# A change to a kernel

A Trainium2 kernel in raw Bass. Each change is traced through the code before it is run; then its result is given, and at the end why.

## The inputs

From the reference program:

~~~python
D_MODEL = 1024
BATCH = 1
SEQ = 512
DEPTH = 2
HEAD_DIM = 64
N_HEADS_TOTAL = D_MODEL // HEAD_DIM
N_HEADS_A = N_HEADS_TOTAL // 4
N_HEADS_B = N_HEADS_TOTAL // 4
N_HEADS_C = N_HEADS_TOTAL // 2
N_KV_C = N_HEADS_C // 4
N_IDX_HEADS = 4
IDX_DIM = HEAD_DIM
TOPK_MAX = 256
WINDOW = 128
BLOCK = 128
ROPE_THETA = 10000.0
NORM_EPS = 1e-6
MIX_WIDTH = N_HEADS_TOTAL * HEAD_DIM
D_FF = -(-8 * D_MODEL // (3 * 256)) * 256
_COLS = (N_HEADS_A * HEAD_DIM, HEAD_DIM, HEAD_DIM,
         N_IDX_HEADS * IDX_DIM, IDX_DIM, N_IDX_HEADS,
         N_HEADS_B * HEAD_DIM, N_HEADS_B * HEAD_DIM, N_HEADS_B * HEAD_DIM,
         N_HEADS_C * HEAD_DIM, N_KV_C * HEAD_DIM, N_KV_C * HEAD_DIM)
IN_COLS = sum(_COLS)
CHUNK = 64
Q_BLOCK = 128
RMS_EPS = 1e-6
SUBLN_EPS = 1e-5
D_MIX = D_MODEL
D_FF_2 = 4 * D_MODEL
DA_WIDTH = D_MIX // 4
DA_V = 64
DA_HEADS = DA_WIDTH // DA_V
DA_QK = DA_V // 2
MLA_WIDTH = D_MIX // 4
MLA_V = 64
MLA_HEADS = MLA_WIDTH // MLA_V
MLA_NOPE = 64
def setup_inputs(seed=0):
    out = dict(first_inputs(seed))
    for name, value in second_inputs(seed + 1).items():
        if name != "x":
            out[name + "_2"] = value
    return out
def setup_inputs(seed=0):
    import zlib
    import numpy as np
    out = dict(_drawn_inputs(seed))
    spreads = {}
    factors = {'ln1': 3.907,
     'ln2': 6.288,
     'qn_a': 8.0,
     'kn_a': 8.0,
     'qn_c': 8.0,
     'kn_c': 8.0,
     'sinks': 22.199,
     'g_out': 5.52,
     'norm_g_2': 16.191,
     'diff_lambda_2': 8.0,
     'diff_subln_g_2': 200.0,
     'mla_q_norm_g_2': 64.0,
     'mla_kv_norm_g_2': 60.127,
     'conv_b_2': 60.176,
     'ssm_norm_g_2': 64.0,
     'b_ada_2': 3.57,
     'a_log_2': 2.69,
     'd_skip_2': 64.0}
    for name, (base, spread) in spreads.items():
        noise = np.random.default_rng([zlib.crc32(name.encode()), seed]).standard_normal(out[name].shape)
        drawn = base * np.exp(spread * noise) if base else spread * noise
        out[name] = jnp.asarray(drawn.astype(out[name].dtype))
    for name, factor in factors.items():
        out[name] = (out[name] * factor).astype(out[name].dtype)
    return out
~~~

## The kernel

This version passes the check below. Parts that the changes do not touch are left out, as marked.

~~~python
import math
from contextlib import ExitStack
import numpy as np
import concourse.bass as bass
from concourse import mybir
F32 = mybir.dt.float32
I32 = mybir.dt.int32
ALU = mybir.AluOpType
ACT = mybir.ActivationFunctionType
AX = mybir.AxisListType
P = 128
SEQ = 512
D = 1024
DEPTH = 2
KT = D // P
QT = SEQ // P
HD = 64
# ... lines 18 to 27 left out
PIECE = 256
PIECES = 6 * D // PIECE
LAYERS = 2 * DEPTH
# ... lines 31 to 44 left out
SIDES = (slice(0, HALF), slice(HALF, SEQ))
X_DVE, X_POOL = (0, 1, 3, 4, 6), (2, 5, 7)
# ... lines 47 to 56 stand in the diff
C_N = C_MISC + 16
def constants():
    c = np.zeros((P, C_N), np.float32)
    i = np.arange(P)
    c[:, C_IDENT:C_IDENT + P] = np.eye(P)
# ... lines 62 to 70 left out
    c[:, C_STRICTNEG:C_STRICTNEG + P] = np.where(i[:, None] < i[None, :], 0, NEG)
    c[:, C_CAUSALNEG:C_CAUSALNEG + P] = np.where(i[None, :] <= i[:, None], 0, NEG)
    c[:, C_BAND:C_BAND + P] = np.where(i[None, :] > i[:, None], 0, NEG)
    c[:, C_BAND + P:C_BAND + 2 * P] = np.where(i[None, :] <= i[:, None], 0, NEG)
    for m in range(16):
        c[64 + m + 16, C_ROTM + 64 + m] = -1
        c[64 + m, C_ROTM + 64 + m + 16] = 1
    c[:, C_DELTA:C_DELTA + P] = np.eye(P)
    c[:, C_CHUNK + SEQ - P:C_CHUNK + SEQ] = np.where(i[None, :] // 64 <= i[:, None] // 64, 0, NEG)
    inv = (1.0 / (np.float32(10000.0) ** (np.arange(0, HD, 2, dtype=np.float32) / np.float32(HD)))).astype(np.float32)
    ang = np.arange(SEQ, dtype=np.float32)[None, :] * inv[i % 32][:, None]
    c[:, C_COS:C_COS + SEQ] = np.cos(ang)
# ... lines 83 to 89 stand in the diff
    for l in range(DEPTH):
        m[:, 2 + l] = 0.8 - 0.6 * np.exp(-0.3 * l)
    inv2 = (1.0 / (np.float32(10000.0) ** (np.arange(0, 32, 2, dtype=np.float32) / np.float32(32)))).astype(np.float32)
    m[64:96, 4] = inv2[np.arange(32) % 16]
    return c
class Signal:
    def __init__(self, sem, per, base=0):
        self.sem, self.per, self.base, self.seen = sem, per, base, 0
    def up(self):
        self.seen += 1
        return self.sem, 1
    def now(self):
        return self.sem, self.base + self.seen
    def after(self, l, k):
        return self.sem, l * self.per + (self.base + k)
    def check(self, times):
        assert self.seen == times * self.per, (self.sem, self.seen, self.per)
class Chain:
    def __init__(self, sem):
        self.sem, self.n = sem, 0
    def up(self):
        self.n += 1
        return self.sem, 1
    def last(self):
        return self.sem, self.n
class Banks:
    def __init__(self, full, free, base):
        self.full, self.free, self.uses = full, free, list(base)
        self.where, self.turn = {}, {}
    def add(self, job, group):
        t = self.turn.get(group, 0)
        self.turn[group] = t + 1
# ... lines 122 to 131 left out
    def ready(self, l, job):
        b, n = self.where[(l,) + job]
        return self.full[b], n + 1
    def taken(self, l, job):
        b, n = self.where[(l,) + job]
        return self.free[b], n + 1
# ... lines 138 to 150 left out
    kind, h, nh, i = group
# ... lines 152 to 221 left out
def ffn_slabs(blk):
    out = []
    for u in FFN1 if blk == 1 else FFN2:
        if slab_of(blk, u) not in out:
# ... lines 226 to 245 stand in the diff
    return o
def order1(l):
# ... lines 248 to 276 left out
    mods = []
# ... lines 278 to 304 left out
        for st in steps:
# ... lines 306 to 314 left out
def jobs1(st):
    kind = st[0]
# ... lines 317 to 330 left out
    if kind in ("sc", "idx"):
# ... lines 332 to 338 left out
    if kind in ("pss", "rope", "ot", "bot"):
        return [(st, SMALL)]
    if kind in ("mg", "mp"):
        return [(st, SIDE if st[1] < MOD_FIRST else SMALL)]
# ... lines 343 to 349 stand in the diff
V2_N = W_LAM + 128
V_LN1, V_LN2, V_QNA, V_KNA, V_QNC, V_KNC, V_SINK, V_GOUT, V1_N = 0, 8, 16, 17, 18, 19, 20, 28, 36
S_C = 0
S_BIAS = S_C + 2 * KT
S_V1 = S_BIAS + LAYERS * 6 * KT
S_V2 = S_V1 + DEPTH * V1_N
S_N = S_V2 + DEPTH * V2_N
# ... lines 357 to 371 left out
    return next(k for k, t in enumerate(TURNS2) if t >= g)
# ... lines 373 to 394 left out
def order2(l):
# ... lines 396 to 409 left out
    for h in range(10):
# ... lines 411 to 416 left out
        if 0 <= h - 2 < 8:
            scans.append([("yo", h - 2)])
# ... lines 419 to 437 left out
    o += ffn_steps(FFN2, 1, l < DEPTH - 1, sums)
# ... lines 439 to 444 stand in the diff
         ("mix", 0): ("mv", 3), ("aqk", 0): ("proj", 17)}
# ... lines 446 to 455 left out
def jobs2(st):
    kind = st[0]
# ... lines 458 to 467 left out
    if kind in ("xd", "G"):
# ... lines 469 to 471 left out
    if kind in ("cqss", "kvss", "kr", "mqr", "dtt"):
        return [(st, OUT + SMALL)]
    if kind in ("sn", "ot"):
# ... lines 475 to 478 left out
        return [(st + (j,), TURN[j:j + 1]) for j in range(len(chunks_of(GROUPS2[st[1]])))]
# ... lines 480 to 486 stand in the diff
def pieces_behind(blk):
    out, q = {}, 0
    slabs = ffn_slabs(blk)
    for n, key in enumerate(slabs):
        out[key] = list(range(q, min(4 * n, 2 * PIECES)))
        q = min(4 * n, 2 * PIECES)
    assert q == 2 * PIECES
# ... lines 494 to 497 left out
for _l in range(DEPTH):
    for _key in ([("mod", s) for s in range(MOD_FIRST)] if _l == 0 else []) + SLABS1:
        ALL_SLABS.append((1, _l) + _key)
        if _l == 0 and _key == ("qb", 0):
            ALL_SLABS += [(1, 0, "mod", s) for s in range(MOD_FIRST, MOD_SLABS)]
for _l in range(DEPTH):
    ALL_SLABS += [(2, _l) + _key for _key in SLABS2]
class Slabs:
    def __init__(self, block, landed):
        self.landed, self.block = landed, block
        self.at = {key: (n % RING, 16 * (n // RING + 1)) for n, key in enumerate(ALL_SLABS)}
    def slot(self, l, key):
        return self.at[(self.block, l) + key][0]
    def ready(self, l, key):
        slot, count = self.at[(self.block, l) + key]
        return self.landed[slot], count
def build(nc, A, out):
    ctx = ExitStack()
    with ctx:
        def sb(name, shape, dt=F32):
            return ctx.enter_context(nc.sbuf_tensor(name, shape, dt))
        def sem(name):
            return ctx.enter_context(nc.semaphore(name))
        cst = sb("cst", [P, C_N])
# ... lines 522 to 529 left out
        sqb = sb("sqb", [P, 2, SEQ])
# ... lines 531 to 535 left out
        modN = sb("modN", [P, 6 * KT])
# ... lines 537 to 539 left out
        bias4 = small[:, S_BIAS:S_BIAS + LAYERS * 6 * KT].rearrange("p (l j) -> p l j", l=LAYERS)
        vall1 = small[:, S_V1:S_V1 + DEPTH * V1_N].rearrange("p (l j) -> p l j", l=DEPTH)
        vall2 = small[:, S_V2:S_V2 + DEPTH * V2_N].rearrange("p (l j) -> p l j", l=DEPTH)
        modT = sb("modT", [P, 6 * KT])
        c4 = sb("c4", [P, LAYERS, KT])
# ... lines 545 to 556 left out
        bank = [ctx.enter_context(nc.psum_tensor(f"bank{i}", [P, SEQ], F32)) for i in range(8)]
        stage = [sel[:, 2 * j:2 * j + 2, :].rearrange("p (k a) n -> p k (a n)", k=1).rearrange(
# ... lines 559 to 564 stand in the diff
        flat_vt = VT[:, :, :].rearrange("p a b -> p (a b)")
        turned = [quarters(flat_vt[:, 0:1024], 4), quarters(flat_vt[:, 1024:2048], 4),
# ... lines 567 to 602 left out
        ones = cst[:, C_ONES:C_ONES + P]
# ... lines 604 to 634 left out
        full = [sem(f"bank_full{i}") for i in range(8)]
        free = [sem(f"bank_free{i}") for i in range(8)]
        landed = [sem(f"slab_landed{i}") for i in range(RING)]
        held = sem("held")
        cst_in, small_in, ident_in = sem("cst_in"), sem("small_in"), sem("ident_in")
        cz_clear, cz_ready = sem("cz_clear"), sem("cz_ready")
        mod_row = sem("mod_row")
        mod_rest = sem("mod_rest")
        x_in = sem("x_in")
        out_done = sem("out_done")
        pos_ready = sem("pos_ready")
        c_exp, c_ready = sem("c_exp"), sem("c_ready")
        x_turned, out_ready = sem("x_turned"), (sem("out_ready0"), sem("out_ready1"))
        pool_order = Chain(sem("pool_order"))
        dve_order, act_order = Chain(sem("dve_order")), Chain(sem("act_order"))
        def sig(name, per, base=0):
            return Signal(sem(name), per, base)
        s1 = dict(
# ... lines 653 to 665 left out
            sx=sig("slab_sums", len(FFN1)), ud=sig("chunk_done", len(OPEN1)), ht=sig("h_turned", 16),
            gd=sig("gate_done", FT1), ut=sig("hidden_turned", FT1 // 2),
# ... lines 668 to 673 stand in the diff
        ml2 = [Signal(s, 16 * PIECES, 16 * PIECES * DEPTH) for s in mland]
        bk1 = plan_banks(STEPS1, jobs1, full, free, [1] * 8)
        sl1, sl2 = Slabs(1, landed), Slabs(2, landed)
        block = ctx.enter_context(nc.Block())
        bk2 = plan_banks(STEPS2, jobs2, full, free, bk1.uses)
# ... lines 679 to 700 left out
        pos_in = sem("pos_in")
        @block.sync
        def _(sp):
            sp.dma_start(small[:, :], A["small"]).then_inc(small_in, 16)
            sp.dma_start(cst[:, 0:2 * P], A["consts"][:, 0:2 * P]).then_inc(ident_in, 16)
# ... lines 706 to 711 left out
            for n, (blk, l, kind, s) in enumerate(ALL_SLABS):
# ... lines 713 to 717 left out
                if n == RING - 1:
                    sp.dma_start(cst[:, 2 * P:C_N], A["consts"][:, 2 * P:C_N]).then_inc(cst_in, 16)
                if blk == 1:
                    for p in BEHIND1.get((kind, s), ()):
                        if p == 0:
                            sp.wait_ge(*bk1.ready(l, ("wo", 1, 0, 0)))
                        if p >= 2:
                            sp.wait_ge(*ma1.after(l, p - 1))
                        piece(l, p)
                elif l < DEPTH - 1:
                    for p in BEHIND2.get((kind, s), ()):
                        if p == 0:
                            sp.wait_ge(*bk2.ready(l, ("wo", 1, 0, 0)))
                        if p >= 2:
                            sp.wait_ge(*ma2.after(l, p - 1))
# ... lines 733 to 739 left out
        def _(pool):
# ... lines 741 to 767 left out
            for l in range(DEPTH):
                for st in STEPS1[l]:
                    kind = st[0]
                    if kind == "pss":
# ... lines 772 to 776 left out
                        pool.wait_ge(*s1["pa"].now())
                    elif kind == "rope":
                        n = st[1]
                        pool.wait_ge(*bk1.ready(l, st))
                        pool.tensor_tensor(PT[:, n, :], PT[:, n, :], cst[:, C_COS:C_COS + SEQ], ALU.mult).then_inc(
# ... lines 782 to 798 left out
                if l == 0:
                    pool.wait_ge(mod_rest, 1)
                    pool.dma_start(posi[64:96, :], A["positions_2"].broadcast_to([32, SEQ])).then_inc(pos_in, 16)
            total = tmp[:, 0, :]
            def add_squares(l, w, n):
                c = SIDES[w] if w < 2 else slice(0, SEQ)
                pool.wait_ge(*s2["psq"].after(l, NS2 + KT * w + n + 1))
                if n > 1:
                    pool.wait_ge(*s2["sa"].now())
# ... lines 808 to 830 left out
        def _(pe):
# ... lines 832 to 838 left out
            def gemm(dst, lhs, rhs, n, ready=None):
                for k in range(n):
                    if ready:
# ... lines 842 to 852 stand in the diff
                b11, b21, b22, f1, (f2, f3, f4) = moving(blk, u)
                kp = chunk((HALF1, HALF2)[blk - 1], u)[1]
                into = [bank[bk.bank(l, product(u, j))] for j in range(4)]
# ... lines 856 to 863 left out
                pe.wait_ge(*landed_at)
                if first:
                    pe.wait_ge(*bk.before(l, product(u, 0)))
                mm = part(0, 0, a11, b11, first, last, left_at)
                if last:
                    mm.then_inc(full[bk.bank(l, product(u, 0))], 1)
                if first:
                    pe.wait_ge(*bk.before(l, product(u, 3)))
                part(3, 0, a12, b21, first, False)
                pe.wait_ge(*sums_at)
                if first:
                    pe.wait_ge(*bk.before(l, product(u, 1)))
                part(1, 0, e2, f2, first, False)
                mm = part(1, HALF, a21, f3, False, last)
                if last:
                    mm.then_inc(full[bk.bank(l, product(u, 1))], 1)
                if first:
                    pe.wait_ge(*bk.before(l, product(u, 2)))
                part(2, 0, e1, f1, first, False)
                mm = part(2, HALF, a22, f4, False, last)
                if last:
                    mm.then_inc(full[bk.bank(l, product(u, 2))], 1)
                mm = part(3, HALF, e4, b22, False, last)
                if last:
                    mm.then_inc(full[bk.bank(l, product(u, 3))], 1)
                else:
                    mm.then_inc(*s["ud"].up())
            def first_pair(blk, l, rest):
                bk, s, sl = (bk1, s1, sl1) if blk == 1 else (bk2, s2, sl2)
# ... lines 893 to 912 left out
                for n, u in enumerate(units):
                    pe.wait_ge(*bk.before(l, product(u, 1)))
                    part(n, 1, HALF, w[n][2], f3, False, lambda k: s["ht"].after(l, k + 1))
                for n, u in enumerate(units):
                    pe.wait_ge(*bk.before(l, product(u, 2)))
# ... lines 918 to 924 left out
            for l in range(DEPTH):
                for st in STEPS1[l]:
# ... lines 927 to 929 left out
                            pe.wait_ge(*bk1.before(l, job))
                    home = bk1.bank(l, st) if bk1.has(l, st) else None
# ... lines 932 to 938 stand in the diff
                        left = None
# ... lines 940 to 948 left out
                    elif kind == "mg":
# ... lines 950 to 952 left out
                        for k in range(KT):
                            r = 32 * (k % 4)
                            mm = pe.matmul(dst[r:r + 32, :], cz[:, k, :], w8[:, k, :], start=(k < 4), stop=(k >= 4),
                                           tile_position=(0, r))
                        mm.then_inc(*done)
                    elif kind == "mp":
# ... lines 959 to 963 left out
                        mm.then_inc(*done)
                    elif kind == "ns":
# ... lines 966 to 969 left out
                        mm.then_inc(*done)
# ... lines 971 to 985 left out
                    elif kind == "projv":
# ... lines 987 to 989 left out
                        gemm(dst[:, 0:V_N], lambda k: hT[:, k, P * i:P * i + P], lambda k: w8[:, k, 0:V_N],
                             KT).then_inc(*done)
                    elif kind == "pss":
                        pe.wait_ge(*s1["psq"].after(l, normed_at[st[1]] + 1))
                        pe.matmul(dst[:, :], bd64, sqb[:, normed_at[st[1]] % 2, :], start=True,
                                  stop=True).then_inc(*done)
                    elif kind == "rope":
# ... lines 997 to 1001 left out
                        pe.matmul(dst[:, :], cst[:, C_ROT64:C_ROT64 + P], PT[:, n, :], start=True,
                                  stop=True).then_inc(*done)
# ... lines 1004 to 1034 left out
                    elif kind == "bpv":
# ... lines 1036 to 1043 left out
                        mm.then_inc(*done)
                    elif kind == "bot":
# ... lines 1046 to 1049 left out
                        mm.then_inc(*done)
                    elif kind == "sc":
# ... lines 1052 to 1057 left out
                        for h in range(h0, h0 + nh):
                            p = slice(HD * (h % 2), HD * (h % 2) + HD)
                            b = bk1.bank(l, st + (("even", "odd")[h % 2],))
                            at = n * ((h - h0) // 2)
# ... lines 1062 to 1077 left out
                    elif kind == "pv":
# ... lines 1079 to 1090 left out
                        mm.then_inc(*done)
                    elif kind == "ot":
# ... lines 1093 to 1096 left out
                        mm.then_inc(*done)
                    elif kind == "wo":
# ... lines 1099 to 1108 left out
                        gemm(dst[:, c], lambda k: w4[:, k, P * n:P * n + P],
                             lambda k: (OC if s == 0 else hT)[:, k, c], 4).then_inc(*done)
            for l in range(DEPTH):
                for st in STEPS2[l]:
# ... lines 1113 to 1115 left out
                            pe.wait_ge(*bk2.before(l, job))
                    home = bk2.bank(l, st) if bk2.has(l, st) else None
# ... lines 1118 to 1124 stand in the diff
                        left = None
                        if u[0] == "dn" and u[2] == 0:
# ... lines 1127 to 1134 left out
                    elif kind == "ns":
                        c, q = (SIDES[st[2]], KT * (1 + st[2])) if st[1] else (slice(0, SEQ), 0)
                        for k in range(KT):
                            pe.wait_ge(*s2["sq"].after(l, q + k + 1))
                            mm = pe.matmul(dst[:, c], ones, hT[:, k, c], start=(k == 0), stop=(k == KT - 1))
                        mm.then_inc(*done)
                    elif kind in ("pj", "proj"):
# ... lines 1142 to 1148 left out
                        if n == 3:
                            pe.sem_inc(held, 1)
                            gemm(dst[64:96, :], lambda k: w[:, k, c:c + 32], lambda k: hT[:, k, :],
                                 KT).then_inc(*done)
# ... lines 1153 to 1162 left out
                    elif kind == "projv":
# ... lines 1164 to 1166 left out
                        gemm(dst[:, 0:264], lambda k: hT[:, k, P * i:P * i + P], lambda k: w8[:, k, 0:264],
                             KT).then_inc(*done)
                    elif kind in ("cqss", "kvss", "sn"):
                        q = [n for n, (job, _) in enumerate(SUMS2) if job == st]
                        for k in q:
                            pe.wait_ge(*s2["psq"].after(l, k + 1))
                            mm = pe.matmul(dst[:, :], ones, sqb[:, k % 2, :], start=(k == q[0]), stop=(k == q[-1]))
                            mm.then_inc(*(done if k == q[-1] else s2["sqr"].up()))
                    elif kind in ("kr", "mqr"):
# ... lines 1176 to 1178 left out
                        pe.matmul(dst[64:96, :], cst[64:96, C_ROTM + 64:C_ROTM + 96], U[64:96, t, :], start=True,
                                  stop=True).then_inc(*done)
                    elif kind in ("mq", "mk", "mv"):
                        base = ring[:, sl2.slot(l, ("mix", 0)), :]
                        pe.wait_ge(*sl2.ready(l, ("mix", 0)))
                        if kind == "mq":
# ... lines 1185 to 1187 left out
                            gemm(dst[0:96, :], lambda k: w[:, k, 96 * h:96 * h + 96], lambda k: U[:, CQ + k, :],
                                 2).then_inc(*done)
                        elif kind == "mk":
                            h = st[1]
                            pe.wait_ge(*s2["hn"].after(l, 3))
                            pe.matmul(dst[0:64, :], base[:, 768 + P * h:768 + P * h + 64], U[:, CKV, :],
                                      start=True, stop=True).then_inc(*done)
                        else:
# ... lines 1196 to 1198 left out
                            pe.matmul(dst[:, 0:256].rearrange("p (h c) -> p h c", h=4),
                                      U[:, CKV, P * i:P * i + P], v, start=True, stop=True).then_inc(*done)
                    elif kind == "dtt":
# ... lines 1202 to 1204 left out
                        mm.then_inc(*done)
                    elif kind == "sc":
# ... lines 1207 to 1210 left out
                        if c == "m":
                            pe.wait_ge(*s2["mr"].after(l, 5))
                            pe.wait_ge(*bk2.taken(l, ("mk", 3)))
                            for hh in range(nh):
                                b = banks[hh % 2]
                                at = n * (hh // 2)
# ... lines 1217 to 1247 left out
                    elif kind == "pv":
# ... lines 1249 to 1260 left out
                        mm.then_inc(*done)
                    elif kind == "ot":
# ... lines 1263 to 1267 left out
                        mm.then_inc(*done)
                    elif kind == "xd":
# ... lines 1270 to 1272 left out
                        mm.then_inc(*done)
                    elif kind == "G":
                        _, g, s = st
                        p = slice(64 * g, 64 * g + 64)
                        pe.matmul(dst[:, P * s:SEQ], U[p, BC, P * s:P * s + P], U[p, CC, P * s:SEQ], start=True,
                                  stop=True).then_inc(*done)
                    elif kind == "da":
# ... lines 1280 to 1284 left out
                        pe.matmul(dst[:, :], cst[0:8, C_SELH + P * h:C_SELH + P * h + P], dtf[:, :], start=True,
                                  stop=True).then_inc(*done)
                    elif kind == "y":
# ... lines 1288 to 1293 left out
                        mm.then_inc(*done)
                    elif kind == "wo":
# ... lines 1296 to 1306 left out
                        gemm(dst[:, c], lambda k: w4[:, k, P * n:P * n + P], lambda k: right[k][:, c], 4).then_inc(*done)
                    elif kind == "post":
                        w, c = (2, slice(0, SEQ)) if st[1] else (st[2], SIDES[st[2]])
                        pe.wait_ge(*s2["sa"].after(l, (KT - 1) * (w + 1)))
                        pe.matmul(dst[:, c], ones, tmp[:, 0, c], start=True, stop=True).then_inc(*done)
            for half in range(2):
                for t in range(4):
                    pe.wait_ge(*x_ready(DEPTH - 1, 4 * half + t))
                for i in range(QT):
                    b = 2 * i + half
                    pe.wait_ge(free[b], final[b])
# ... lines 1318 to 1321 left out
        def _(act):
            def first_product(bk, sets, l, u):
                n = sets.index(u[:3])
                act.wait_ge(*bk.ready(l, product(u, 0)))
                if n >= 2:
                    act.wait_ge(*bk.taken(l, ("p",) + sets[n - 2] + (3,)))
                b = bk.bank(l, product(u, 0))
                act.activation(first[n % 2], bank[b][:, 0:HALF], ACT.Copy).then_inc(free[b], 1)
# ... lines 1330 to 1333 left out
            for l in range(DEPTH):
                act.preload_act_table_set("natural_log_exp_and_others")
                act.sem_clear(act_order.sem)
                act_order.n = 0
                for st in STEPS1[l]:
# ... lines 1339 to 1359 left out
                    elif kind == "nh":
# ... lines 1361 to 1366 left out
                        for n, k in enumerate(ORDER[w]):
                            act.wait_ge(*s1["xn"].after(l, q + n + 1))
                            act.activation(hT[:, k, c], hT[:, k, c], ACT.Identity,
                                           bias=modT[:, 24 * w + k:24 * w + k + 1],
# ... lines 1371 to 1392 left out
                    elif kind == "pss":
# ... lines 1394 to 1398 left out
                        act.activation(nw[:, k % 2, :], src[:, :], ACT.Identity,
                                       bias=cst[:, C_MISC + 5:C_MISC + 6], scale=-0.5 / HD).then_inc(
# ... lines 1401 to 1438 left out
                    elif kind == "bpv":
# ... lines 1440 to 1445 left out
                        at = sqb[:, h // 2, :].rearrange("p (j d) -> p j d", j=4)[:, :, HD * (h % 2):HD * (h % 2) + HD]
# ... lines 1447 to 1526 left out
            for l in range(DEPTH):
                act.preload_act_table_set("natural_log_exp_and_others")
                act.sem_clear(act_order.sem)
                act_order.n = 0
                def squares(q, src):
# ... lines 1532 to 1543 left out
                    act.activation(sqb[:, q % 2, c], src, ACT.Square).then_inc(*s2["psq"].up())
                def root(job, r, scale, e, done, c=slice(0, SEQ)):
                    act.wait_ge(*bk2.ready(l, job))
                    b = bk2.bank(l, job)
                    act.activation(rb[:, r, c], bank[b][:, c], ACT.Ln, bias=e, scale=scale).then_inc(free[b], 1)
                    act.wait_ge(*bk2.taken(l, job))
                    act.activation(rb[:, r, c], rb[:, r, c], ACT.Exp, scale=-0.5).then_inc(*done)
                for st in STEPS2[l]:
# ... lines 1552 to 1559 left out
                    elif kind == "nq":
                        for k in range(KT):
                            act.wait_ge(*(x_ready(l - 1, k) if l else s1["xd"].after(DEPTH - 1, k // 2 + 1)))
# ... lines 1563 to 1570 left out
                    elif kind == "nh":
# ... lines 1572 to 1575 left out
                        for n, k in enumerate(ORDER[w]):
                            act.wait_ge(*s2["xn"].after(l, q + n + 1))
                            act.activation(hT[:, k, c], hT[:, k, c], ACT.Identity,
                                           bias=modT[:, 24 * w + k:24 * w + k + 1],
# ... lines 1580 to 1603 left out
                    elif kind == "dt":
# ... lines 1605 to 1607 left out
                        act.activation(dtu[:, :, :], dtu[:, :, :], ACT.Ln, bias=ones[:, 0:1]).then_inc(
# ... lines 1609 to 1636 left out
                    elif kind == "tp":
# ... lines 1638 to 1640 left out
                        for part, (a, z) in enumerate(chunks_of(GROUPS2[g])):
                            job = st + (part,)
                            act.wait_ge(*bk2.ready(l, job))
                            act.activation(rowT[g % 2][:, P * a:P * z], bank[bk2.bank(l, job)][:, 0:P * (z - a)],
                                           ACT.Copy).then_inc(free[bk2.bank(l, job)], 1)
# ... lines 1646 to 1706 left out
                    elif kind == "ys":
                        w, n = st[1:3]
                        if w == 0:
                            s = st[3]
                            act.wait_ge(*s2["wd"].after(l, KT * s + n + 1))
# ... lines 1712 to 1717 stand in the diff
                        act.wait_ge(*s2["psq"].after(l, NS2 + 2 * KT + n + 1))
                        act.activation(y_tile(n), y_tile(n), ACT.Copy, scale=modG[:, 1, n:n + 1]).then_inc(*s2["yg"].up())
# ... lines 1720 to 1737 left out
        def _(dve):
            def link(ins):
                ins.then_inc(*dve_order.up())
                dve.wait_ge(*dve_order.last())
            for t in range(KT):
                dve.wait_ge(full[t], 1)
                dve.tensor_copy(xT[:, t, :], bank[t][:, :]).then_inc(free[t], 1)
            dve.wait_ge(c_exp, 1)
            link(dve.tensor_scalar(csc[:, :, :], csc[:, :, :], 1.0, None, ALU.add))
# ... lines 1747 to 1756 stand in the diff
                    if j == 0:
                        ins = dve.tensor_scalar(a, w[:, k, :], c[:, j:j + 1], None, ALU.mult)
                    else:
                        ins = dve.scalar_tensor_tensor(a, w[:, k, :], c[:, j:j + 1], a, ALU.mult, ALU.add)
                    if k < KT // 2 - 1:
# ... lines 1762 to 1767 stand in the diff
                link(dve.tensor_tensor(b12, b12, b11, ALU.subtract))
                link(dve.tensor_tensor(t[0], b22, b12, ALU.subtract))
                dve.tensor_tensor(t[2], b21, t[0], ALU.subtract).then_inc(*ready)
            def turn_first(l, s):
                lo, hi = hT[:, 0:4, :], hT[:, 4:8, :]
                t, ht = turned, s["ht"]
# ... lines 1774 to 1786 left out
            def recombine(bk, l, u, left=None, right=None):
                b = [bank[bk.bank(l, product(u, j))] for j in range(4)]
                f = [free[bk.bank(l, product(u, j))] for j in range(4)]
                dve.wait_ge(*bk.taken(l, product(u, 0)))
                dve.wait_ge(*bk.ready(l, product(u, 1)))
                link(dve.tensor_tensor(sum2, b[1][:, 0:HALF], first[set_turn(bk, u)], ALU.add))
                dve.tensor_tensor(sum3, b[1][:, HALF:SEQ], sum2, ALU.add).then_inc(f[1], 1)
                dve.wait_ge(*bk.taken(l, product(u, 1)))
                dve.wait_ge(*bk.ready(l, product(u, 2)))
# ... lines 1796 to 1799 left out
                dve.wait_ge(*bk.taken(l, product(u, 2)))
                dve.wait_ge(*bk.ready(l, product(u, 3)))
                low, high = (sum2, sum4) if left is None else (left[:, 0:HALF], left[:, HALF:SEQ])
# ... lines 1803 to 1809 stand in the diff
            dve.tensor_copy(cz[:, :, 0:1], c4[:, 0, :].unsqueeze(2)).then_inc(cz_ready, 1)
            dve.wait_ge(cst_in, 16)
# ... lines 1812 to 1815 left out
            for l in range(DEPTH):
                dve.sem_clear(dve_order.sem)
# ... lines 1818 to 1822 left out
                for st in STEPS1[l]:
# ... lines 1824 to 1826 left out
                    freed = (free[home], 1) if home is not None else None
                    if kind == "mp":
                        sl = st[1]
                        dve.wait_ge(*bk1.ready(l, st))
                        dve.tensor_tensor(modT[:, 4 * sl:4 * sl + 4], src[:, 0:4], bias4[:, 0, 4 * sl:4 * sl + 4],
# ... lines 1832 to 1842 left out
                    elif kind == "prep":
                        link(dve.tensor_copy(modT[:, :], modN[:, :]))
# ... lines 1845 to 1848 left out
                                link(ins)
                        ins.then_inc(*s1["mod"].up())
# ... lines 1851 to 1867 stand in the diff
                    elif kind == "tn":
                        turn_first(l, s1)
                    elif kind == "angles":
                        dve.wait_ge(pos_in, 16)
                        rows = slice(64, 96)
                        pf, turns, ang = sqb[rows, 0, :], sqb[rows, 1, :], yB[rows, 0, :]
                        link(dve.tensor_copy(pf, posi[rows, :]))
                        link(dve.tensor_scalar(ang, pf, cst[rows, C_MISC + 4:C_MISC + 5], None, ALU.mult))
# ... lines 1876 to 1888 left out
                    elif kind == "unit" and closes(st[1:]):
# ... lines 1890 to 1899 left out
                        else:
# ... lines 1901 to 1906 left out
                            if u[1] == 1:
                                ins.then_inc(*s1["xd"].up())
                                dve.wait_ge(*s1["xd"].now())
# ... lines 1910 to 1927 left out
                    elif kind == "rope":
# ... lines 1929 to 1932 left out
                        dve.tensor_tensor(tmp[:, 0, :], src[:, :], cst[:, C_SIN:C_SIN + SEQ], ALU.mult).then_inc(
# ... lines 1934 to 1979 left out
                    elif kind == "br":
                        _, h, s = st
                        for kt in ((0, 1) if s == 0 else (2,)):
# ... lines 1983 to 1987 left out
                            dve.tensor_tensor(z, z, bank[b][:, 0:n], ALU.subtract).then_inc(free[b], 1)
# ... lines 1989 to 1999 left out
                    elif kind == "bon":
# ... lines 2001 to 2004 left out
                        at = sqb[:, h // 2, :].rearrange("p (j d) -> p j d", j=4)[:, :, HD * (h % 2):HD * (h % 2) + HD]
                        dve.tensor_tensor(at, at, sb_[:, 4:8].unsqueeze(2).broadcast_to([P, 4, HD]), ALU.mult).then_inc(
                            *s1["bn"].up())
                    elif kind == "sc":
# ... lines 2009 to 2019 left out
                        for hh in range(nh):
                            job = st + (("even", "odd")[hh % 2],)
                            b = bk1.bank(l, job)
                            at = n * (hh // 2)
# ... lines 2024 to 2027 left out
                            if hh >= nh - 2:
                                ins.then_inc(free[b], 1)
# ... lines 2030 to 2050 left out
                    elif kind == "on":
# ... lines 2052 to 2057 left out
                        dve.tensor_tensor(o, o, stat[:, 24:24 + nh].unsqueeze(2).broadcast_to([P, nh, HD]),
# ... lines 2059 to 2068 left out
            for l in range(DEPTH):
                dve.sem_clear(dve_order.sem)
                dve_order.n = 0
                link(dve.tensor_copy(vec[:, :], vall2[:, l, :]))
                for st in STEPS2[l]:
                    kind = st[0]
                    home = bk2.bank(l, st) if bk2.has(l, st) else None
                    src = bank[home] if home is not None else None
                    freed = (free[home], 1) if home is not None else None
# ... lines 2078 to 2094 stand in the diff
                        turn(U[:, i, :], U[:, j, :], [hidden_turned(n, t)[:, i, :] for t in range(3)], s2["ut"].up())
                    elif kind == "tn":
                        turn_first(l, s2)
                    elif kind == "unit" and closes(st[1:]):
# ... lines 2099 to 2104 left out
                        else:
# ... lines 2106 to 2109 left out
                            dve.wait_ge(*s2["yd"].now())
                    elif kind == "prep":
                        link(dve.tensor_copy(modT[:, :], modN[:, :]))
# ... lines 2113 to 2121 left out
                        for w in range(2):
# ... lines 2123 to 2125 left out
                            dve.tensor_reduce(sm[:, w:w + 1], sm[:, 16:48], AX.X, ALU.add).then_inc(
# ... lines 2127 to 2190 left out
                    elif kind == "sc":
# ... lines 2192 to 2199 left out
                        if c == "m":
                            for hh in range(nh):
                                job = st + (("even", "odd")[hh % 2],)
                                b = bk2.bank(l, job)
                                at = n * (hh // 2)
# ... lines 2205 to 2209 left out
                                if hh >= nh - 2:
                                    ins.then_inc(free[b], 1)
                        else:
                            for half in range(2):
# ... lines 2214 to 2220 left out
                                ins.then_inc(free[b], 1)
# ... lines 2222 to 2259 left out
                    elif kind == "on":
# ... lines 2261 to 2270 left out
                        dve.tensor_tensor(o, o, r.unsqueeze(2).broadcast_to([P, nh, HD]), ALU.mult).then_inc(*s2["un"].up())
# ... lines 2272 to 2305 left out
                    elif kind == "yo":
# ... lines 2307 to 2310 left out
                        dve.scalar_tensor_tensor(U[p, XC + h // 2, :], U[p, XC + h // 2, :],
                                                 vec[p, W_DSK + h // 2:W_DSK + h // 2 + 1], bank[b][p, :],
                                                 ALU.mult, ALU.add).then_inc(free[b], 1)
# ... lines 2314 to 2425 left out
    for n, (blk, l, kind, s) in enumerate(ALL_SLABS):
# ... lines 2427 to 2438 left out
~~~

## The check

Each version is built for the chip and then run in the instruction-level simulator with its race detector on. The run must end, and the outputs must be finite and agree with the reference within bounds. A version can fail by a data race, a semaphore race, a deadlock, NaN or inf, wrong values, a read of memory that it has not written, or a refusal by the build. The simulator fills memory that was never written with NaN and refuses most reads of bytes that still belong to an earlier tile.

## Change 1, to the kernel above

~~~diff
--- before.py
+++ after.py
@@ -47,10 +47,11 @@
 ORDER = ((0, 1, 2, 3, 4, 5, 6, 7), (0, 4, 1, 5, 2, 6, 3, 7))
 C_IDENT, C_ONES, C_BD64, C_ROT64, C_TRI, C_STRICT, C_STRICTNEG, C_CAUSALNEG = (P * i for i in range(8))
 C_BAND = 8 * P
-C_ROTM = 10 * P
+C_FOLD = 10 * P
 C_COS = 11 * P
 C_SIN = C_COS + SEQ
 C_SELH = C_SIN + SEQ
+C_ROTM = C_SELH
 C_DELTA = C_SELH + 8 * P
 C_CHUNK = C_DELTA + SEQ
 C_MISC = C_CHUNK + SEQ
@@ -83,7 +84,9 @@
     c[:, C_SIN:C_SIN + SEQ] = np.sin(ang)
     for h in range(8):
         c[h, C_SELH + h * P:C_SELH + (h + 1) * P] = 1
+    c[:, C_FOLD:C_FOLD + P] = (i[:, None] % 32) == (i[None, :] % 32)
     m = c[:, C_MISC:]
+    m[:, 8:12] = (i[:, None] // 32) == np.arange(4)[None, :]
     m[:, 0] = EPS
     m[:, 1] = SUB_EPS
     m[:, 5] = -0.5 * EPS
@@ -226,20 +229,19 @@
             out.append(slab_of(blk, u))
     return out
 def ffn_steps(units, wide, mods, after):
-    o, turn, at = [], 0, {}
+    o, turn, at = [], 0, None
     for t, u in enumerate(units):
-        if mods and 0 <= t - 3 < PIECES:
-            o.append(("mb", t - 3, at[t - 3]))
+        if mods and t == PIECES + 2:
+            o.append(("mb", at))
         o.append(("unit",) + u)
         turn += closes(u)
         if t + 2 < len(units):
             o.append(("S",) + units[t + 2])
-        if mods:
-            if 0 <= t - 1 < PIECES:
-                o += [("ma", 2 * t - 2), ("ma", 2 * t - 1)]
-            if 0 <= t - 2 < PIECES:
-                at[t - 2] = 4 * ((turn + 1) % 2)
-                o.append(("mm", t - 2, at[t - 2]))
+        if mods and 0 <= t - 1 < PIECES:
+            o += [("ma", 2 * t - 2), ("ma", 2 * t - 1), ("mt", t - 1)]
+        if mods and t == PIECES + 1:
+            at = 4 * ((turn + 1) % 2)
+            o.append(("mm", at))
         if u[0] == "gu" and u[2] == wide - 1:
             o.append(("turn", u[1]))
         o += after(t)
@@ -343,7 +345,7 @@
     if kind == "ns":
         return [(st, SIDE[1:3] if st[1:] == (1, 1) else SIDE)]
     if kind == "mm":
-        return [(st, (st[2],))]
+        return [(st, (st[1],))]
     return []
 W_NG, W_SUBLN, W_QN, W_KVN, W_CW, W_CB, W_DSK, W_SNG, W_DTB, W_ALOG, W_LI, W_LAM = (
     0, 32, 33, 35, 36, 60, 66, 70, 74, 82, 90, 91)
@@ -439,6 +441,7 @@
     o += [(s, 1, n) for s in ("ys", "yg") for n in (KT - 2, KT - 1)] + [("post", 1)]
     return o
 STEPS2 = [order2(l) for l in range(DEPTH)]
+MOD_BANK2 = next(st[1] for st in STEPS2[0] if st[0] == "mm")
 SLABS2 = ([("xbc", 0), ("bv", 0), ("cq", 0), ("z", 0), ("mix", 0), ("aqk", 0)]
           + [("wo", s) for s in range(2)] + ffn_slabs(2))
 LAST2 = {("xbc", 0): ("proj", 9), ("bv", 0): ("projv", 3), ("cq", 0): ("proj", 3), ("z", 0): ("proj", 13),
@@ -480,7 +483,7 @@
     if kind == "pv":
         return [(st, OUT)]
     if kind == "mm":
-        return [(st, (st[2],))]
+        return [(st, (st[1],))]
     if kind in ("ns", "post"):
         return [(st, SIDE[1:3] if st == ("ns", 1, 1) else SIDE)]
     return []
@@ -559,6 +562,7 @@
             "p o (k n) -> p (o k) n", k=KT // 2) for j in range(2)]
         acc = [nw[:, 0, 0:PIECE], nw[:, 0, PIECE:2 * PIECE]]
         first = [nw[:, 1, 0:HALF], nw[:, 1, HALF:SEQ]]
+        mod_turned, mod_sums = sqb[:, 0, 0:PIECE], sqb[:, 1, 0:8 * PIECES]
         sum2, sum4, sum3, sumx = rb[:, 0, 0:HALF], rb[:, 0, HALF:SEQ], rb[:, 1, 0:HALF], rb[:, 1, HALF:SEQ]
         def quarters(t, k):
             return t.rearrange("p (k n) -> p k n", k=k)
@@ -668,6 +672,8 @@
             xd=sig("x_updated", NQ),
         )
         macc = sem("mod_summed")
+        folded = sem("mod_folded")
+        mt1, mt2 = Signal(folded, 1), Signal(folded, 1, DEPTH)
         mland = [sem("mod_landed0"), sem("mod_landed1")]
         ma1, ma2 = Signal(macc, 2 * PIECES), Signal(macc, 2 * PIECES, 2 * PIECES * DEPTH)
         ml1 = [Signal(s, 16 * PIECES) for s in mland]
@@ -842,11 +848,9 @@
                         pe.wait_ge(*ready(k))
                     mm = pe.matmul(dst, lhs(k), rhs(k), start=(k == 0), stop=(k == n - 1))
                 return mm
-            def mod_product(p, summed, dst):
-                pe.wait_ge(*summed)
-                for j in range(2):
-                    mm = pe.matmul(dst[:, j:j + 1], acc[p % 2][:, P * j:P * j + P], ones[:, 0:1], start=True, stop=True)
-                return mm
+            def mod_product(folded_at, dst):
+                pe.wait_ge(*folded_at)
+                return pe.matmul(dst[:, 0:8 * PIECES], cst[:, C_FOLD:C_FOLD + P], mod_sums, start=True, stop=True)
             def strassen(blk, l, u, n, landed_at, sums_at, left_at):
                 bk, s = (bk1, s1) if blk == 1 else (bk2, s2)
                 a11, a12, a21, a22, (e1, e2, e4) = weights(blk, l, u, n)
@@ -932,7 +936,7 @@
                     dst = bank[home] if home is not None else None
                     done = (full[home], 1) if home is not None else None
                     if kind == "mm":
-                        mod_product(st[1], ma1.after(l, 2 * st[1] + 2), dst).then_inc(*done)
+                        mod_product(mt1.after(l, 1), dst).then_inc(*done)
                     elif kind == "unit":
                         u = st[1:]
                         n = FFN1.index(u)
@@ -1118,7 +1122,7 @@
                     dst = bank[home] if home is not None else None
                     done = (full[home], 1) if home is not None else None
                     if kind == "mm":
-                        mod_product(st[1], ma2.after(l, 2 * st[1] + 2), dst).then_inc(*done)
+                        mod_product(mt2.after(l, 1), dst).then_inc(*done)
                     elif kind == "unit":
                         u = st[1:]
                         n = FFN2.index(u)
@@ -1712,6 +1716,8 @@
                             squares(NS2 + KT * s + n, U[:, Y0[n], SIDES[s]])
                         else:
                             act.wait_ge(*s2["yd"].after(l, n // 2 + 1))
+                            if n == 0 and l < DEPTH - 1:
+                                act.wait_ge(*bk2.taken(l, ("mm", MOD_BANK2)))
                             squares(NS2 + 2 * KT + n, y_tile(n))
                     elif kind == "yg":
                         n = st[2]
@@ -1747,10 +1753,8 @@
             link(dve.reciprocal(csc[:, :, :], csc[:, :, :]))
             for l in range(LAYERS):
                 link(dve.tensor_tensor(c4[:, l, :], cT[:, l // DEPTH, :], csc[:, l // DEPTH, :], ALU.mult))
-            def mod_sum(q, landed_at, read_at, c, done_at):
+            def mod_sum(q, landed_at, c, done_at):
                 dve.wait_ge(*landed_at)
-                if read_at:
-                    dve.wait_ge(*read_at)
                 a, w = acc[(q // 2) % 2], stage[q % 2]
                 for k in range(KT // 2):
                     j = KT // 2 * (q % 2) + k
@@ -1762,6 +1766,23 @@
                         link(ins)
                 ins.then_inc(macc, 1)
                 dve.wait_ge(*done_at)
+            def mod_fold(p, done):
+                link(dve.transpose(mod_turned, acc[p % 2]))
+                ins = dve.tensor_reduce(mod_sums[:, 8 * p:8 * p + 8], mod_turned.rearrange("p (b i) -> p b i", i=32), AX.X,
+                                        ALU.add)
+                if p == PIECES - 1:
+                    ins.then_inc(*done.up())
+                else:
+                    link(ins)
+            def mod_take(bk, l, st, bias):
+                job, turned = ("mm", st[1]), sqb[:, 0, 0:8 * PIECES].rearrange("p (j q) -> p j q", q=4)
+                dve.wait_ge(*bk.ready(l, job))
+                dve.tensor_tensor(turned, bank[st[1]][:, 0:8 * PIECES].rearrange("p (j q) -> p j q", q=4),
+                                  cst[:, C_MISC + 8:C_MISC + 12].unsqueeze(1).broadcast_to([P, 2 * PIECES, 4]),
+                                  ALU.mult).then_inc(free[st[1]], 1)
+                dve.wait_ge(*bk.taken(l, job))
+                link(dve.tensor_reduce(modN[:, :], turned, AX.X, ALU.add))
+                link(dve.tensor_tensor(modN[:, :], modN[:, :], bias, ALU.add))
             def turn(lo, hi, t, ready):
                 b11, b12, b21, b22 = lo[:, 0:HALF], lo[:, HALF:SEQ], hi[:, 0:HALF], hi[:, HALF:SEQ]
                 link(dve.tensor_tensor(t[1], b22, b12, ALU.subtract))
@@ -1803,7 +1824,6 @@
                 dve.tensor_tensor(high, b[3][:, HALF:SEQ], sum4, ALU.add).then_inc(*dve_order.up())
                 dve.tensor_tensor(low, b[3][:, 0:HALF], first[set_turn(bk, u)], ALU.add).then_inc(f[3], 1)
                 dve.wait_ge(*bk.taken(l, product(u, 3)))
-            mm_of = {}
             def set_turn(bk, u):
                 return (SETS1 if bk is bk1 else SETS2).index(u[:3]) % 2
             dve.wait_ge(cz_clear, 1)
@@ -1851,17 +1871,11 @@
                     elif kind == "ma":
                         q = st[1]
                         p = q // 2
-                        mod_sum(q, ml1[q % 2].after(l, 16 * (p + 1)), bk1.ready(l, mm_of[p - 2]) if p >= 2 else None,
-                                c4[:, l + 1, :], ma1.after(l, q + 1))
-                    elif kind == "mm":
-                        mm_of[st[1]] = st
+                        mod_sum(q, ml1[q % 2].after(l, 16 * (p + 1)), c4[:, l + 1, :], ma1.after(l, q + 1))
+                    elif kind == "mt":
+                        mod_fold(st[1], mt1)
                     elif kind == "mb":
-                        job = mm_of[st[1]]
-                        c = 2 * st[1]
-                        dve.wait_ge(*bk1.ready(l, job))
-                        dve.tensor_tensor(modN[:, c:c + 2], bank[st[2]][:, 0:2], bias4[:, l + 1, c:c + 2],
-                                          ALU.add).then_inc(free[st[2]], 1)
-                        dve.wait_ge(*bk1.taken(l, job))
+                        mod_take(bk1, l, st, bias4[:, l + 1, :])
                     elif kind == "turn":
                         i, j, n = hidden(1, st)
                         turn(U[:, i, :], U[:, j, :], [hidden_turned(n, t)[:, i, :] for t in range(3)], s1["ut"].up())
@@ -2078,17 +2092,11 @@
                     if kind == "ma":
                         q = st[1]
                         p = q // 2
-                        mod_sum(q, ml2[q % 2].after(l, 16 * (p + 1)), bk2.ready(l, mm_of[p - 2]) if p >= 2 else None,
-                                c4[:, LAYERS - 1, :], ma2.after(l, q + 1))
-                    elif kind == "mm":
-                        mm_of[st[1]] = st
+                        mod_sum(q, ml2[q % 2].after(l, 16 * (p + 1)), c4[:, LAYERS - 1, :], ma2.after(l, q + 1))
+                    elif kind == "mt":
+                        mod_fold(st[1], mt2)
                     elif kind == "mb":
-                        job = mm_of[st[1]]
-                        c = 2 * st[1]
-                        dve.wait_ge(*bk2.ready(l, job))
-                        dve.tensor_tensor(modN[:, c:c + 2], bank[st[2]][:, 0:2], bias4[:, LAYERS - 1, c:c + 2],
-                                          ALU.add).then_inc(free[st[2]], 1)
-                        dve.wait_ge(*bk2.taken(l, job))
+                        mod_take(bk2, l, st, bias4[:, LAYERS - 1, :])
                     elif kind == "turn":
                         i, j, n = hidden(2, st)
                         dve.wait_ge(*s2["ua"].after(l, 2 * st[1] + 2))
~~~

### Trace

1. Hunks in order.
 - Constants: `C_FOLD` takes column 10P, `C_ROTM` aliases `C_SELH`. The fold matrix and misc columns 8..11 are filled.
 - `ffn_steps`: one `mm` at t=25 and one `mb` at t=26 (PIECES = 6·1024/256 = 24), with an `mt` after every pair of `ma`.
 - `jobs1`, `jobs2`: the bank comes from `st[1]`. `MOD_BANK2` is new.
 - `build`: `mod_turned = sqb[:, 0, 0:256]`, `mod_sums = sqb[:, 1, 0:192]`, semaphore `mod_folded` with `mt1`, `mt2`.
 - PE: one matmul into `dst[:, 0:192]` replaces two per piece.
 - ACT: one wait before the `ys` square with n=0.
 - DVE: `mod_sum` loses `read_at`. `mod_fold` and `mod_take` are new, and `mm_of` goes.

2. Constants. Do ROTM and SELH collide? ROTM fills rows 64..95 at columns C_SELH+64..+95. SELH fills only `c[h, ...]`, h = 0..7. The printed reads are `cst[64:96, C_ROTM + 64:C_ROTM + 96]` and `cst[0:8, C_SELH + ...]`, on disjoint rows. FOLD occupies 10P..11P, between BAND's end and C_COS. Misc columns 0..5 were used, and 8..11 lie under the 16 reserved. The layout is sound.

3. Arithmetic. The Trainium skill (VectorE) says the DVE transpose works on separate 32×32 blocks. So `mod_turned[32q+r, 32b+i] = acc[32q+i, 32b+r]`. Reducing i gives `mod_sums[32q+r, 8p+b]`, the sum over quadrant q of column 32b+r. FOLD adds the four quadrants: `out[m, 8p+b]` is the full sum of column 32b + m%32. The wanted column 128j+m has b = 4j + m//32. Viewed as 48×4, the mask `(i // 32) == q` keeps q = m//32, and the reduce gives `modN[m, 2p+j]`. For p=0, j=1, m=40 it keeps b=5, column 168 = 128+40. For p=23 the columns are 184..191, inside 192. Values are right.

4. Operands. The transpose and its reduce stay in SBUF. The matmul has fp32 operands in SBUF and writes 192 columns, 768 bytes of one 2 KiB bank, with `start=True`. `mod_take` has one PSUM input and one SBUF mask. The reduce outputs are [128,8] and [128,48]. These match, and the last equals modN's 6·KT = 48.

5. `acc` reuse without `read_at`. Piece 2 rewrites acc[0]. Its former reader was PE; now it is `link(dve.transpose(mod_turned, acc[p % 2]))`, and the link waits for that transpose. The last `ma` is waited through `done_at` before the transpose reads. Closed for p = 0, 12 and 23.

6. Fold count. Only p=23 increments `folded`. Block 1 gives 1 and 2; `mt1.after(l, 1)` is l+1. Block 2 at l=0 gives 3, and `mt2.after(0, 1)` = 0+2+1 = 3. Earlier reduces are linked, so PE sees all 192 columns. The last reduce reads `mod_turned` and is not linked. Can `mod_take` overwrite it early? `mod_take` waits for the bank filled by PE, and PE waited for `folded`, so the chain holds.

7. Banks. `mm` at t=25 takes `4 * ((turn + 1) % 2)` by the old formula, and `mb` comes before unit 26. The free increment is one per job, on `free[st[1]]`, after the only PSUM read. Planned uses and increments agree.

8. `sqb` during block 1's FFN. The attention uses (`pss`, `bon`, `bot`) feed the output product and the norm, which DVE awaits before FFN work. `angles` also writes sqb rows 64..95; its place in `order1` is left out, so nothing is concluded from it.

9. `sqb` during block 2's FFN. ACT's `squares(NS2 + 2 * KT + n, y_tile(n))` writes `sqb[:, q % 2, c]`, so n=0 and n=1 cover both slots, whatever the parity of NS2. The guard before n=0 is `act.wait_ge(*bk2.taken(l, ("mm", MOD_BANK2)))`. Which instruction raises that count? In `mod_take` it is
 `dve.tensor_tensor(turned, bank..., mask, ALU.mult).then_inc(free[st[1]], 1)`,
 and after it comes `link(dve.tensor_reduce(modN[:, :], turned, AX.X, ALU.add))`. `turned` is `sqb[:, 0, 0:192]`. The wait therefore covers PE's read of slot 1 and the write of slot 0, but not the reduce's read of slot 0.

10. Does another ACT wait order that reduce before the slot 0 square? The printed one is `s2["yd"].after(l, n // 2 + 1)`, value 1 for both n=0 and n=1. The question is whether the first yd increment follows `mb` on DVE. The unit list is left out. The printed shapes suggest 16 gu and 16 dn units: 32 hidden tiles in pairs, and four output pairs. `u[1] == 1` on `xd` suggests two passes of dn. With two chunks per set, the second pass would be t=24..31 and its first set would close at t=25, one step before `mb` at t=26. Then yd=1 precedes `mod_take`. That layout is an inference, but the added guard is needed only if yd does not already give the order.

11. With that layout, could the guard deadlock? `mb` comes on DVE before unit 26, and `mm` on PE before unit 26, so ACT stalled at `ys` n=0 withholds nothing that `mb` needs. If yd=1 came several closings earlier, ACT's missing `first_product` could block DVE, but this cannot be shown.

12. Could the second square be ordered otherwise? It shares yd=1 with the first. Pool's `add_squares` waits on ACT's psq, not on DVE. A later `first_product` waits for product 3 of two sets before, at t=25, still before `mb`. PE's reuse of the mm bank waits for the same early increment. The first printed DVE event past the reduce that ACT meets is yd=2, needed by n=2. Some waits in `squares` are left out; their visible partners are the readers PE and Pool.

13. Other removals. `modN` is read by the next `prep` on DVE, after linked writes. Dropping `mm_of` removes no needed wait.

14. Weighing. Values, fold counts, banks and constants hold. The weak spot is slot 0 of sqb in block 2, layer 0: DVE's reduce reads `turned` after the increment that already lets ACT's squares overwrite `sqb[:, 0, :]`. Nothing printed orders the two once the first yd precedes `mb`. A race detector would report a read against a write on different engines. The doubt is where the hidden unit list puts the first yd; if that is after `mb`, the version passes. The forecast is a data race.

Verdict before the run: it fails with a data race (chance of passing: 30 in 100).

### Result

The version failed with a data race.

~~~text
RaceCondition: Single-core race (core 0)
WRITE(sqb) without proper synchronization with prior op READ(sqb) which is DVE instruction #2977, but this WRITE is only synchronized with DVE instructions through #2976.
Prior Instruction I-21287 : DVE TensorReduce wait:S[bank_free0]>=124 out=[dt.float32@modN_set:[[48, 128], [1, 48]]] in=[dt.float32@sqb_set:[[1024, 128], [4, 48], [1, 4]]] op=AluOpType.add axis=AxisListType.X  update:S[dve_order]++1
Current Instruction I-14164 : ACT Activation wait:S[bank_full7]>=143 out=[dt.float32@sqb_set:[[1024, 128], [1, 512]]] in=[dt.float32@U_set+14848:[[16384, 128], [1, 512]], 0, 1, 0] func=ActivationFunctionType.Square  update:S[squares_2]++1
~~~

## Trying a fix

Step 9 found this. #2977 is the `modN` reduce of `turned`; its wait `bank_free0>=124` is satisfied by the multiply, #2976, whose release the guard also counts. ACT's Square, itself waiting on `bank_full7>=143`, then overwrites slot 0. The release must move to the reduce.

~~~diff
--- before.py
+++ after.py
@@ -1778,9 +1778,9 @@
                 job, turned = ("mm", st[1]), sqb[:, 0, 0:8 * PIECES].rearrange("p (j q) -> p j q", q=4)
                 dve.wait_ge(*bk.ready(l, job))
-                dve.tensor_tensor(turned, bank[st[1]][:, 0:8 * PIECES].rearrange("p (j q) -> p j q", q=4),
-                                  cst[:, C_MISC + 8:C_MISC + 12].unsqueeze(1).broadcast_to([P, 2 * PIECES, 4]),
-                                  ALU.mult).then_inc(free[st[1]], 1)
+                link(dve.tensor_tensor(turned, bank[st[1]][:, 0:8 * PIECES].rearrange("p (j q) -> p j q", q=4),
+                                       cst[:, C_MISC + 8:C_MISC + 12].unsqueeze(1).broadcast_to([P, 2 * PIECES, 4]),
+                                       ALU.mult))
+                dve.tensor_reduce(modN[:, :], turned, AX.X, ALU.add).then_inc(free[st[1]], 1)
                 dve.wait_ge(*bk.taken(l, job))
-                link(dve.tensor_reduce(modN[:, :], turned, AX.X, ALU.add))
                 link(dve.tensor_tensor(modN[:, :], modN[:, :], bias, ALU.add))
             def turn(lo, hi, t, ready):
~~~

The link orders the multiply before the reduce, and the reduce now gives the one bank release. Both the ACT guard and the next user of the bank therefore wait for both instructions, and the bias add still waits before it reads `modN`. Bank counts stay the same; `link` keeps its own count. No new wait crosses engines, so a deadlock is unlikely. The remaining risk is a second race in `sqb` that the first one hid. Chance of passing: 88 in 100.

The patched version passed the check.

The pass confirms that one release after the reduce orders the slot 0 read before ACT's squares, with no deadlock; it was not run on a chip. The fault is cured. What is given up is a possible overlap: the bank's next writer also waits for the reduce, which reads no PSUM. "The release must move to the reduce" is too strong: a separate signal raised after the reduce, awaited by ACT's guard, would order it too.

## Why change 1 failed

A wait orders only what precedes the increment that it counts. `free[st[1]]` was raised after the last read of the bank, which is not the last read of the scratch in `sqb`.

Before the change the piece work used no `sqb`: the bias add took the bank and wrote `modN` in one instruction, so its release had nothing left to protect in `sqb`.

On a chip (not run) the engines are parallel, and the Trainium skill's overview calls unsynchronised access to the same memory a real hazard. Squares could replace products before the reduce reads them and spoil `modN`.

The trace in hindsight. The forecast was right, and step 9 decided it: the wait does not cover "the reduce's read of slot 0". The arithmetic of steps 1, 3 and 6 holds: PIECES = 24, `mod_sums` has 192 columns, `mm` at t = 25 and `mb` at t = 26, and `mt2.after(0, 1)` = 3.

Steps 10 to 12 rested on an inferred unit list and left-out waits of `squares`. The failing run settles that no other wait covered the reduce. Step 11's deadlock doubt is settled too: in the patched version the guard waits for a later DVE instruction than before, and the run ends. Step 8 left `angles` open; the patched version keeps the same use of `sqb` and passes.

To carry over. When the next writer of shared scratch waits for a semaphore raised for something else, such as a free PSUM bank, check that the increment follows the last use of the scratch, or that another wait orders that use.
